# A change to a kernel

A Trainium2 kernel in raw Bass. Each change is traced through the code before it is run; then its result is given, and at the end why.

## The inputs

From the reference program:

~~~python
D_MODEL = 1024
BATCH = 1
SEQ = 512
DEPTH = 1
CHUNK = 64
EPS = 1e-6
D_MIX = D_MODEL
ATT_HEADS = 8
ATT_KV_HEADS = 2
ATT_HEAD_DIM = 64
ATT_REP = ATT_HEADS // ATT_KV_HEADS
WINDOW = 128
WIN_CHUNKS = WINDOW // CHUNK
ATT_WIDTH = ATT_HEADS * ATT_HEAD_DIM
KV_WIDTH = ATT_KV_HEADS * ATT_HEAD_DIM
SGU_WIDTH = D_MIX - ATT_WIDTH
SGU_GROUPS = 4
SGU_GROUP_DIM = SGU_WIDTH // SGU_GROUPS
SGU_LEN = 128
IN_WIDTH = ATT_WIDTH + 2 * KV_WIDTH + 2 * SGU_WIDTH
PEER_HEADS = 8
N_KEYS = 128
N_EXPERTS = N_KEYS * N_KEYS
PEER_TOPK = 16
D_KEY = 256
D_HALF = D_KEY // 2
PEER_TOKEN_BLOCK = 128
kernel_name = "hybrid_swa_sink_gmlp_peer_block"
_drawn_inputs = setup_inputs
def setup_inputs(seed: int = 0) -> dict:
    key = jax.random.key(seed)
    ks = jax.random.split(key, 20)
    D = D_MODEL
    nrm = lambda k, shape, s: jax.random.normal(k, shape, jnp.float32) * s
    gain = lambda k: 1.0 + nrm(k, (DEPTH, D), 0.05)
    return {
        "x": nrm(ks[0], (BATCH, SEQ, D), 1.0),
        "c": nrm(ks[1], (BATCH, D), 1.0),
        "w_ada": nrm(ks[2], (DEPTH, D, 6 * D), 0.5 * D ** -0.5),
        "b_ada": nrm(ks[3], (DEPTH, 6 * D), 0.01),
        "g_pre_mix": gain(ks[4]),
        "g_post_mix": gain(ks[5]),
        "g_pre_ffn": gain(ks[6]),
        "g_post_ffn": gain(ks[7]),
        "w_in": nrm(ks[8], (DEPTH, D, IN_WIDTH), D ** -0.5),
        "attn_sinks": nrm(ks[9], (DEPTH, ATT_HEADS), 1.0),
        "sgu_norm": 1.0 + nrm(ks[10], (DEPTH, SGU_WIDTH), 0.05),
        "sgu_w": nrm(ks[11], (DEPTH, SGU_GROUPS, SGU_LEN, SGU_LEN), SGU_LEN ** -0.5),
        "sgu_b": 1.0 + nrm(ks[12], (DEPTH, SGU_GROUPS, SGU_LEN), 0.1),
        "w_out": nrm(ks[13], (DEPTH, D_MIX, D), D_MIX ** -0.5),
        "peer_query": nrm(ks[14], (DEPTH, D, PEER_HEADS * D_KEY), D ** -0.5),
        "peer_keys": nrm(ks[15], (DEPTH, PEER_HEADS, 2, N_KEYS, D_HALF), D_HALF ** -0.5),
        "peer_down": nrm(ks[16], (DEPTH, N_EXPERTS, D), D ** -0.5),
        "peer_up": nrm(ks[17], (DEPTH, N_EXPERTS, D), D ** -0.5),
    }
def setup_inputs(seed=0):
    import zlib
    import numpy as np
    out = dict(_drawn_inputs(seed))
    spreads = {}
    factors = {'g_post_ffn': 4.136, 'attn_sinks': 4.288}
    for name, (base, spread) in spreads.items():
        noise = np.random.default_rng([zlib.crc32(name.encode()), seed]).standard_normal(out[name].shape)
        drawn = base * np.exp(spread * noise) if base else spread * noise
        out[name] = __import__('jax').numpy.asarray(drawn.astype(out[name].dtype))
    for name, factor in factors.items():
        out[name] = (out[name] * factor).astype(out[name].dtype)
    return out
~~~

## The kernel

This version passes the check below. Parts that the changes do not touch are left out, as marked.

~~~python
from contextlib import ExitStack
import concourse.bass as bass
from concourse import mybir
F32 = mybir.dt.float32
F32R = mybir.dt.float32r
U32 = mybir.dt.uint32
ALU = mybir.AluOpType
ACT = mybir.ActivationFunctionType
AXX = mybir.AxisListType.X
P = 128
D = 1024
T = 512
KT = D // P
# ... lines 14 to 18 left out
SGU = D - ATT
GROUPS = SGU // P
IN_W = ATT + 2 * KVW + 2 * SGU
K_AT, V_AT = ATT, ATT + KVW
U_AT, SV_AT = ATT + 2 * KVW, ATT + 2 * KVW + SGU
PH = 8
TOPK = 16
KEYS = 128
TILES = KEYS
EPS = 1e-6
LOWEST = -3.0e38
ADA_COLUMN_A = [2, 3, 0, 1]
ADA_ROW_1 = [4, 5]
ADA_COLUMN_B = [8, 9, 6, 7]
ADA_ROW_2 = [10, 11]
ADA_ORDER = ADA_COLUMN_A + ADA_ROW_1 + ADA_COLUMN_B + ADA_ROW_2
ADA_SLOTS, ADA_PIECES = 3, 4
SH1, SC1, SH2, SC2 = 0, 8, 24, 32
# ... lines 37 to 43 stand in the diff
HEAD_STEPS = 3 * 20 + 12
TB = 8
BY_ACT = 2
GB = NB - 1
TD = GB * P
PICKS = PH * TOPK
ROWS_16, ROWS_4 = 3, 8
AT_4 = ROWS_16 * TOPK
AT_1 = AT_4 + (ROWS_4 - ROWS_16) * 4
SUMS = AT_1 + TOPK - ROWS_4
OUTS = 2 * GB
IN_FRONT, PER_HEAD, AT_PICKS, BETWEEN = 4, 5, 10, 3
TURNS, AFTER = TD // (2 * TB), 4
PICKS_G = IN_FRONT + PER_HEAD * (PH - 1) + AT_PICKS
FIRST_G = PICKS_G + BETWEEN
AFTER_G = FIRST_G + TURNS
EARLY = AFTER_G + AFTER
# ... lines 61 to 63 left out
SLOTS = 3
# ... lines 65 to 67 left out
def rounds_plan():
    steps, late = [], 0
    for r in range(ROUNDS):
# ... lines 71 to 74 left out
        for half in range(2):
            if r:
                steps.append(("D", a + half))
            for _ in range((quota + 1 - half) // 2):
# ... lines 79 to 84 left out
UPS = [n for kind, n in PLAN if kind == "U"]
# ... lines 86 to 89 left out
AHEAD = 2
# ... lines 91 to 95 left out
DOTS_EARLY = DOTS_ROUTING + DOTS_TURNS
# ... lines 97 to 109 left out
def row_use(n):
    return sum(row_slot(m) == row_slot(n) for m in range(n + 1))
# ... lines 112 to 119 left out
    first = LAST_DOT + 2
# ... lines 121 to 125 left out
def ada_use(n):
    return sum(ada_slot(m) == ada_slot(n) for m in range(n + 1))
# ... lines 128 to 135 left out
    def wait(self, but=0):
# ... lines 137 to 151 left out
def build_block(nc, x, c, w_ada, b_ada, g_pre_mix, g_post_mix, g_pre_ffn, g_post_ffn, w_in, attn_sinks,
                sgu_norm, sgu_w, sgu_b, w_out, peer_query, peer_keys, peer_down, peer_up, down_t, keys_t, w_q, out):
    ctx = ExitStack()
    with ctx:
# ... lines 156 to 164 left out
        modc = kept("modc", [48])
        scale1 = kept("scale1", [KT])
# ... lines 167 to 173 left out
        hThi = Region(nc, x1_at, kept.at)("hThi", [KT, T], F32R)
# ... lines 175 to 195 left out
        hT = r("hT", [KT, T])
        hTlo = Region(nc, hT_at, r.at)("hTlo", [KT, T], F32R)
        w_in_at = r.at
        w_in_sb = r("w_in_sb", [KT, IN_W])
        w_lo = Region(nc, w_in_at, r.at)("w_lo", [KT, IN_W], F32R)
# ... lines 201 to 316 left out
        for k in range(2):
            r = Region(nc, stage_at + k * KEYS * CHUNK_T * 4, stage_at + (k + 1) * KEYS * CHUNK_T * 4)
            for g in range(2):
                gate[g].append(r(f"gate{g}_{k}", [CHUNKS, GSET, CHUNK_T]))
# ... lines 321 to 327 left out
        bank = [ctx.enter_context(nc.psum_tensor(f"bank{i}", [P, 512], F32)) for i in range(8)]
# ... lines 329 to 340 left out
        def w_part(i):
            if W_SV <= i < W_U:
                rows = slice(2 * (i - W_SV), 2 * (i - W_SV) + 2)
                return rows, slice(SV_AT, SV_AT + SGU), whi_sv[:, rows, :]
            rows = slice(0, KT)
            if i == W_K:
                return rows, slice(K_AT, K_AT + KVW), whi_k[:]
            if i == W_V:
                return rows, slice(V_AT, V_AT + KVW), whi_v[:]
            if i < W_V:
                return rows, slice((i - W_Q) * P, (i - W_Q + 1) * P), whi_q[i - W_Q][:]
            at = (i - W_U) * P
            return rows, slice(U_AT + at, U_AT + at + P), whi_u[:, :, at:at + P]
        def out_half(q, s):
            return slice(2 * q, 2 * q + 2), slice(s * 512, s * 512 + 512)
        def halves_of(b):
            return (1, 0) if b == NB - 1 else (0, 1)
        def mixed(b, s):
            return 2 * b + halves_of(b).index(s) + 1
# ... lines 360 to 368 left out
        ada_in = [[sem(f"ada_in{i}_{q}") for q in range(ADA_PIECES)] for i in range(ADA_SLOTS)]
# ... lines 370 to 375 left out
        gate_in = [[sem(f"gate_in{g}_{i}") for i in range(2)] for g in range(2)]
# ... lines 377 to 381 left out
        pe_rows, pe_wT, pe_ada, pe_h1, pe_z = (sem(n) for n in ("pe_rows", "pe_wT", "pe_ada", "pe_h1", "pe_z"))
# ... lines 383 to 388 left out
        act_hhi, act_w, dve_hlo, dve_w = (sem(n) for n in ("act_hhi", "act_w", "dve_hlo", "dve_w"))
        act_silu, act_ss, act_root, act_h1, act_z, act_sv = (
            sem(n) for n in ("act_silu", "act_ss", "act_root", "act_h1", "act_z", "act_sv"))
# ... lines 392 to 401 left out
        dve_ms, dve_rms1, dve_mod, dve_h1, dve_wT = (
            sem(n) for n in ("dve_ms", "dve_rms1", "dve_mod", "dve_h1", "dve_wT"))
# ... lines 404 to 417 left out
        def _(sp):
# ... lines 419 to 433 left out
            sp.dma_start(w_in_sb[:, :, ATT:U_AT], w_in_v[:, :, ATT:U_AT]).then_inc(w_kv_in, 16)
            sp.dma_start(w_in_sb[:, :, 0:ATT], w_q.rearrange("(k p) n -> p k n", p=P)).then_inc(w_q_in, 16)
# ... lines 436 to 441 left out
            sp.dma_start(w_in_sb[:, :, SV_AT:], w_in_v[:, :, SV_AT:]).then_inc(w_sv_in, 16)
            load_ada(5)
            load_ada(6)
            sp.dma_start(w_in_sb[:, :, U_AT:SV_AT], w_in_v[:, :, U_AT:SV_AT]).then_inc(w_u_in, 16)
# ... lines 446 to 534 left out
            for kind, n in PLAN:
# ... lines 536 to 541 left out
                elif u < TILES:
# ... lines 543 to 554 left out
            for n, b in enumerate((GB, 0, 1, 2)):
                for s in range(2):
                    half = slice(s * 512, s * 512 + 512)
# ... lines 558 to 561 left out
        def _(gp):
# ... lines 563 to 576 left out
            def split_wq(h, s):
                gp.wait_ge(act_wq, 2 * h + s + 1)
                gp.tensor_tensor(wqlo[s][:], wq[s][:], wqhi[s][:].bitcast(F32), ALU.subtract).then_inc(wq_lo, 1)
            def measure_hits(h):
# ... lines 581 to 585 left out
                for s in range(2):
                    gp.tensor_tensor(hit[s][:], pairf[h % 2][:, s].unsqueeze(3).broadcast_to([P, NB, TOPK, TOPK]),
                                     iota[:, 0:TOPK].unsqueeze(1).unsqueeze(1).broadcast_to([P, NB, TOPK, TOPK]),
                                     ALU.subtract).then_inc(pool_off, 1)
# ... lines 590 to 639 left out
        def _(act):
# ... lines 641 to 645 left out
            for b in range(NB):
                act.wait_ge(x_in[b], 16)
                act.activation(xn1[:, b, :], x1[:, b, :], ACT.Square, accum_out=ssq[:, b:b + 1]).then_inc(act_ss, 1)
            act.wait_ge(dve_ms, 1)
            act.activation(root[:, 0:NB], ssq[:, 0:NB], ACT.Sqrt).then_inc(act_root, 1)
            act.wait_ge(dve_rms1, 1)
            act.wait_ge(zeros_ok, 3)
            for b in range(NB):
                act.activation(xn1[:, b, :], x1[:, b, :], ACT.Identity, bias=kT[:, 0:1],
                               scale=root[:, b:b + 1]).then_inc(act_xn1, 1)
            def w_hi(i):
                rows_i, columns_i, hi = w_part(i)
                act.activation(hi, w_in_sb[:, rows_i, columns_i], ACT.Copy).then_inc(act_w, 1)
# ... lines 659 to 672 stand in the diff
                w_hi(i)
            act.wait_ge(pe_wT, 1)
            w_hi(W_V)
            def scores_out(b):
                if b >= 2:
                    act.wait_ge(pe_pt, 2 * b - 2)
                for s in range(2):
                    act.wait_ge(pe_s, 2 * b + s + 1)
                    act.activation(s_sb[b % 2][:, 4 * s:4 * s + 4, :].rearrange("p h k -> p (h k)"),
                                   bank[1 + s][:], ACT.Copy).then_inc(act_s, 1)
            def exps(b):
                act.wait_ge(dve_sub, 2 * b + 2)
                for k in range(HEADS):
                    act.activation(s_sb[b % 2][:, k, :], s_sb[b % 2][:, k, :], ACT.Exp, bias=amin[:, k:k + 1],
                                   accum_out=asum[:, k:k + 1]).then_inc(act_exp, 1)
                act.activation(asink[b % 2][:], asink[b % 2][:], ACT.Exp).then_inc(act_exp, 1)
            def transposed_out(b):
                if b >= 2:
                    act.wait_ge(pe_o, b - 1)
                for s in range(2):
                    act.wait_ge(pe_pt, 2 * b + s + 1)
                    act.activation(pT[b % 2][:, 4 * s:4 * s + 4, :].rearrange("p h k -> p (h k)"),
                                   bank[3 + s][:], ACT.Copy).then_inc(act_pt, 1)
            def attended_out(b):
                act.wait_ge(pe_o, b + 1)
# ... lines 698 to 703 stand in the diff
                    act.activation(kT[:, CHUNK:], got[:], ACT.Copy).then_inc(act_z, 1)
                elif m < Z_V:
                    act.activation(qT[:, m - Z_Q, :], got[:], ACT.Copy, scale=HD ** -0.5).then_inc(act_z, 1)
                elif m == Z_V:
                    act.activation(vT[:, CHUNK:], got[:], ACT.Copy).then_inc(act_z, 1)
                elif m == Z_VS:
                    act.activation(v[:].rearrange("p b n -> p (b n)"), got[:], ACT.Copy)
                    act.activation(vs[:].rearrange("p b n -> p (b n)"), bank[4][:], ACT.Copy).then_inc(act_z, 1)
                elif m < Z_U:
                    act.activation(sv[:, m - Z_SV, :], got[:], ACT.Gelu, accum_out=svsum[:, m - Z_SV:m - Z_SV + 1]).then_inc(act_z, 1)
                else:
                    act.activation(uT[:, m - Z_U, :], got[:], ACT.Gelu).then_inc(act_z, 1)
                if m == Z_Q + 1:
# ... lines 717 to 719 left out
                elif m == Z_V:
# ... lines 721 to 723 left out
                elif m == Z_SV:
                    scores_out(0)
                elif m == Z_SV + 1:
                    exps(0)
                    scores_out(1)
                elif m == Z_SV + 2:
                    transposed_out(0)
                    exps(1)
                elif m == Z_SV + 3:
                    attended_out(0)
                    scores_out(2)
                elif m == Z_U:
                    transposed_out(1)
                    exps(2)
                elif m == Z_U + 1:
                    attended_out(1)
                    scores_out(3)
                    for b in range(NB):
                        act.wait_ge(dve_center, b + 1)
                        if b:
                            act.wait_ge(act_sv, b)
                        act.activation(ajunk, sv[:, b, :], ACT.Square,
                                       accum_out=ssq[:, 4 + b:5 + b]).then_inc(act_sv, 1)
                elif m == Z_U + 2:
                    transposed_out(2)
# ... lines 749 to 764 stand in the diff
            out_hi(3, 1)
            act.wait_ge(act_o, NB)
            act.wait_ge(dve_sgu, GROUPS)
            heads_hi(0)
            heads_hi(1)
            for q in range(4):
                out_hi(q, 0)
            for b in range(2, NB):
                heads_hi(b)
            def weights_hi(h, halves, first=False):
                for s in halves:
                    act.wait_ge(wq_in[s], 16 * h + 16)
                    if not first:
                        act.wait_ge(pe_q, 2 * h - 1 + s)
                    act.activation(wqhi[s][:], wq[s][:], ACT.Copy).then_inc(act_wq, 1)
            def down_hi(n, s, first=False):
# ... lines 781 to 783 left out
                act.activation(dhi[s][:], down_tile(n)[:], ACT.Copy).then_inc(act_dhi, 1)
# ... lines 785 to 792 left out
            def queries_out(h, halves, first=False):
                for s in halves:
# ... lines 795 to 797 left out
                    act.activation(pqT[s][:], bank[1 + s][:], ACT.Copy).then_inc(act_q, 1)
            def scores_of_out(h, halves, first=False):
                for s in halves:
# ... lines 801 to 803 left out
                    act.activation(score[s][:].rearrange("p b k -> p (b k)"), bank[3 + s][:],
                                   ACT.Copy).then_inc(act_sc, 1)
            def hits_of(h, s):
# ... lines 807 to 810 left out
                act.activation(flat, flat, ACT.Relu, bias=ones[:, 0:1], scale=-1.0).then_inc(act_hit, 1)
# ... lines 812 to 827 left out
            def h2_hi(b):
                act.wait_ge(dve_htmp, KT * (b + 1))
                act.activation(h2hi[:, :, b * P:(b + 1) * P], htmp[b % 2][:], ACT.Copy).then_inc(act_h2, 1)
# ... lines 831 to 851 left out
            for s in range(2):
                act.wait_ge(pe_hn, s + 1)
                act.activation(h2nat[:, s * 512:s * 512 + 512], bank[3 + s][:], ACT.Copy).then_inc(act_hn, 1)
# ... lines 855 to 862 left out
            for h in range(1, PH):
# ... lines 864 to 873 left out
                if h == PH - 1:
                    act.wait_ge(dve_bsub, 1)
                    best_exp(slice(0, PH - 1))
# ... lines 877 to 885 left out
            best_exp(slice(PH - 1, PH))
# ... lines 887 to 891 left out
            for k in range(3):
                act.wait_ge(pe_pick, k + 1)
                act.activation(pickT[:, k, :], bank[4 + k][:, 0:TD], ACT.Copy).then_inc(act_pick, 1)
            act.wait_ge(act_pick, 3)
            act.wait_ge(dve_ids, PH)
            def hot_rows(m, u):
                for k in range(TB - BY_ACT, TB):
                    act.activation(onehot2[u][:, k, :], iota[:], ACT.Abs, bias=pickT[:, 1, m * TB + k:m * TB + k + 1],
                                   scale=-1.0).then_inc(act_away, 1)
                act.wait_ge(act_away, BY_ACT * (m + 1))
                own = onehot2[u][:, TB - BY_ACT:, :]
                act.activation(own, own, ACT.Relu, bias=ones[:, 0:1], scale=-1.0).then_inc(act_hot, 1)
            def gates_out(w, i, u):
                for s in range(2):
                    act.wait_ge(pe_g, 4 * (TURNS_C * w + i) + 2 * u + s + 1)
                    act.activation(
                        stage[w % 2][:, :, i * (2 * TB) + u * TB + 4 * s:i * (2 * TB) + u * TB + 4 * s + 4],
                        bank[1 + 2 * u + s][:].rearrange("p (t i) -> p i t", t=4),
                        ACT.Copy).then_inc(act_g, 1)
            def store_chunk(w, keys_1, signal):
                act.dma_start(gates_dram[w, :, keys_1, :], stage[w % 2][:, keys_1, :]).then_inc(signal, 16)
            def store_turns(w):
                act.wait_ge(act_g, (w + 1) * (CHUNK_T // 4))
                if w < CHUNKS - 1:
                    store_chunk(w, slice(0, KEYS), stored[w % 2])
                else:
                    store_chunk(w, slice(0, 16), stored_part[0])
                    store_chunk(w, slice(EARLY, EARLY + 16), stored_part[0])
                    store_chunk(w, slice(16, EARLY), stored_part[1])
                    store_chunk(w, slice(EARLY + 16, KEYS), stored_part[1])
# ... lines 922 to 937 left out
            def act_hi(u):
# ... lines 939 to 942 left out
                act.activation(ahi[j][:], gelu[j][:], ACT.Copy).then_inc(act_ahi, 1)
            def up_hi(u):
# ... lines 945 to 948 left out
                act.activation(uhi[j][:], up[j][:], ACT.Copy).then_inc(act_uhi, 1)
# ... lines 950 to 966 left out
            for k, (kind, n) in enumerate(PLAN):
# ... lines 968 to 971 left out
                elif u < TILES:
# ... lines 973 to 982 left out
            for b in range(GB):
                for s in range(2):
# ... lines 985 to 988 left out
                    if s == 0:
                        act.wait_ge(act_ss, NB + 3 * NB + 2 * b + 2)
                        act.activation(ssq[:, 24 + b:25 + b], ssq[:, 24 + b:25 + b], ACT.Identity, bias=eps[:],
                                       scale=1.0 / D).then_inc(act_half, 1)
                act.wait_ge(act_half, b + 1)
                act.wait_ge(act_ss, NB + 3 * NB + 2 * b + 3)
                act.activation(root[:, 16 + b:17 + b], ssq[:, 28 + b:29 + b], ACT.Sqrt, bias=ssq[:, 24 + b:25 + b],
                               scale=1.0 / D).then_inc(act_root, 1)
        @block.vector
        def _(ve):
            ch = Chain(ve, dve)
            def mean_square(dst, src, width):
                return ve.tensor_scalar(dst, src, 1.0 / width, EPS, ALU.mult, ALU.add)
# ... lines 1002 to 1004 left out
            def multiply_ada(n, between=None):
                if n >= 2:
                    ve.wait_ge(pe_ada, n - 1)
                a, dst = ada[ada_slot(n)], part[n % 2]
                for k in range(KT):
# ... lines 1010 to 1013 left out
                    if k < 2:
                        ch.mark(ve.tensor_scalar(dst[:, k, :], a[:, k, :], c_col[:, k:k + 1], None, ALU.mult))
# ... lines 1016 to 1018 left out
                    ch.mark(ve.scalar_tensor_tensor(out=dst[:, k % 2, :], in0=a[:, k, :], scalar=c_col[:, k:k + 1],
                                                    in1=dst[:, k % 2, :], op0=ALU.mult, op1=ALU.add))
                ch.wait()
                ve.tensor_tensor(dst[:, 0, :], dst[:, 0, :], dst[:, 1, :], ALU.add).then_inc(dve_ada, 1)
# ... lines 1023 to 1025 left out
            got = bank[6][:].rearrange("p (g i) -> p g i", g=GROUPS)
            ch.link(ve.tensor_copy(wT[0:CHUNK, :, :], got[0:CHUNK]))
            ve.tensor_copy(wT[CHUNK:P, :, CHUNK:P], got[CHUNK:P, :, CHUNK:P]).then_inc(dve_wT, 1)
            def w_low(i):
                rows_i, columns_i, hi = w_part(i)
                ve.wait_ge(act_w, i + 1)
                ve.tensor_tensor(w_lo[:, rows_i, columns_i], w_in_sb[:, rows_i, columns_i], hi.bitcast(F32),
                                 ALU.subtract).then_inc(dve_w, 1)
            def square_of_x():
                ve.wait_ge(act_ss, NB)
                mean_square(ssq[:, 0:NB], ssq[:, 0:NB], D).then_inc(dve_ms, 1)
            def add_bias(first):
                ch.mark(ve.tensor_tensor(modc[:, first:first + KT], bank[0][:, first:first + KT],
                                         columns[:, ROW_B + first:ROW_B + first + KT], ALU.add))
            def make_scale(dst, first, row_g):
                return ve.scalar_tensor_tensor(out=dst[:], in0=modc[:, first:first + KT], scalar=1.0,
                                               in1=columns[:, row_g:row_g + KT], op0=ALU.add, op1=ALU.mult)
# ... lines 1043 to 1051 stand in the diff
            ch.wait()
            make_scale(scale1, SC1, ROW_G1).then_inc(dve_mod, 1)
# ... lines 1054 to 1068 stand in the diff
                half = gg[:, s * 512:s * 512 + 512]
                ve.tensor_tensor(half, bank[7][:], half, ALU.add).then_inc(dve_gg, 1)
            def softmax_front(b):
                s = s_sb[b % 2]
                sink = asink[b % 2]
                ve.wait_ge(act_s, 2 * b + 2)
                if b == 0:
                    ch.link(ve.memset(s[0:CHUNK, :, 0:CHUNK], LOWEST))
                ch.link(ve.tensor_reduce(out=amax[:], in_=s[:], axis=AXX, op=ALU.max))
                ch.link(ve.tensor_tensor(amax[:], amax[:], sinks[:], ALU.max))
                ve.tensor_tensor(sink[:], sinks[:], amax[:], ALU.subtract).then_inc(dve_sub, 1)
                ve.tensor_scalar(amin[:], amax[:], -1.0, None, ALU.mult).then_inc(dve_sub, 1)
            def softmax_back(b):
# ... lines 1082 to 1086 left out
            def spatial(g):
                ve.wait_ge(pe_sgu, g + 1)
                ve.wait_ge(act_z, Z_U + g + 1)
                dst = catT[:, 4 + g, :]
                ch.link(ve.tensor_tensor(dst.rearrange("p (b i) -> p b i", b=NB),
                                         bank[SGU_BANKS[g]][:].rearrange("p (b i) -> p b i", b=NB),
                                         sgub[:, g].unsqueeze(1).broadcast_to([P, NB, P]), ALU.add))
                ve.tensor_tensor(dst, dst, uT[:, g, :], ALU.mult).then_inc(dve_sgu, 1)
            w_low(W_Q)
            w_low(W_Q + 1)
            w_low(W_Q + 2)
            multiply_ada(4)
            w_low(W_Q + 3)
            w_low(W_V)
# ... lines 1101 to 1104 left out
            for i in range(W_SV, W_U):
                w_low(i)
# ... lines 1107 to 1110 left out
            w_low(W_U)
            w_low(W_U + 1)
# ... lines 1113 to 1116 left out
            w_low(W_U + 2)
            w_low(W_U + 3)
# ... lines 1119 to 1122 left out
            ve.wait_ge(act_z, Z_U)
# ... lines 1124 to 1133 left out
            for b in range(NB):
                ve.scalar_tensor_tensor(out=sv[:, b, :], in0=sv[:, b, :], scalar=root[:, 4 + b:5 + b], in1=sgun[:],
                                        op0=ALU.mult, op1=ALU.mult).then_inc(dve_vn, 1)
            softmax_back(3)
            for g in range(GROUPS):
                spatial(g)
            def out_lo(q, s):
                rows_q, half = out_half(q, s)
                ve.wait_ge(act_w, W_PARTS + 4 * (1 - s) + q + 1)
                ve.tensor_tensor(wo_lo[:, rows_q, half], w_out_sb[:, rows_q, half], wo_hi[s][:, rows_q, :].bitcast(F32),
                                 ALU.subtract).then_inc(dve_w, 1)
            def heads_lo(b):
                tokens = slice(b * P, (b + 1) * P)
# ... lines 1147 to 1155 stand in the diff
                out_lo(q, 0)
            heads_lo(2)
            ve.wait_ge(gp_in, 32)
            ve.wait_ge(dve_gg, 4)
            for gg, gp in ((gg1, gp1), (gg2, gp2)):
                ch.mark(ve.tensor_tensor(gg[:], gg[:], gp[:], ALU.mult))
            def mix_norms(b, between=None):
                ve.wait_ge(act_ss, NB + 3 * b + 2)
                ch.link(ve.tensor_tensor(ssq[:, 16 + b:17 + b], ssq[:, 8 + 2 * b:9 + 2 * b], ssq[:, 9 + 2 * b:10 + 2 * b], ALU.add))
                mean_square(ssq[:, 16 + b:17 + b], ssq[:, 16 + b:17 + b], D).then_inc(dve_ms, 1)
                ve.wait_ge(act_root, 3 + 2 * b)
                ch.link(ve.reciprocal(root[:, 8 + b:9 + b], root[:, 8 + b:9 + b]))
                for s in range(2):
                    half = slice(s * 512, s * 512 + 512)
# ... lines 1170 to 1182 left out
            def h2_front(b, halves=(0, 1)):
                if b >= 2:
                    ve.wait_ge(dve_h2, b - 1)
                for j in (j for j in range(KT) if j // 4 in halves):
                    if j % 4 == 0:
                        ve.wait_ge(pe_h2, 2 * b + j // 4 + 1)
                    ve.tensor_scalar(htmp[b % 2][:, j, :], bank[5 + j // 4][:, (j % 4) * P:(j % 4 + 1) * P],
                                     scale2[:, j:j + 1], modc[:, SH2 + j:SH2 + j + 1], ALU.mult, ALU.add).then_inc(dve_htmp, 1)
            def h2_lo(b):
                block = slice(b * P, (b + 1) * P)
# ... lines 1193 to 1195 left out
                ve.tensor_tensor(h2lo[:, :, block], htmp[b % 2][:], h2hi[:, :, block].bitcast(F32),
                                 ALU.subtract).then_inc(dve_h2, 1)
            def down_lo(n, s):
                ve.wait_ge(act_dhi, n + 1)
                ve.tensor_tensor(dlo[s][:], down_tile(n)[:], dhi[s][:].bitcast(F32), ALU.subtract).then_inc(dve_dlo, 1)
# ... lines 1201 to 1208 left out
            def query_lo(s):
                ve.wait_ge(act_wq, s + 1)
                ve.tensor_tensor(wqlo[s][:], wq[s][:], wqhi[s][:].bitcast(F32), ALU.subtract).then_inc(wq_lo, 1)
# ... lines 1212 to 1231 left out
            def top16(values, found, places, between):
                for half in range(2):
                    k = slice(8 * half, 8 * half + 8)
                    for b in range(NB):
                        if half == 1:
                            after_the_list(b)
                        elif b == 0:
# ... lines 1239 to 1250 left out
            def next_lo():
                nonlocal next_low
                down_lo(next_low, next_low % 2)
                next_low += 1
            def no_lo():
                pass
            def row_op(n):
# ... lines 1258 to 1262 left out
                elif n == PICKS:
# ... lines 1264 to 1283 left out
            def sums(h, between):
                ch.wait()
                for at, a, a_end, wide in ((0, 0, ROWS_16, TOPK), (AT_4, ROWS_16, ROWS_4, 4), (AT_1, ROWS_4, TOPK, 1)):
                    tall = a_end - a
                    last = ve.tensor_tensor(
# ... lines 1289 to 1297 left out
            def picks_of(h):
# ... lines 1299 to 1312 left out
                ch.link(ve.scalar_tensor_tensor(out=start[:], in0=a, scalar=float(TOPK), in1=start[:],
                                                op0=ALU.mult, op1=ALU.min))
                ch.link(ve.scalar_tensor_tensor(out=start[:], in0=a, scalar=float(AT_1 - ROWS_4), in1=start[:],
                                                op0=ALU.add, op1=ALU.min))
                ve.tensor_tensor(b, place[:], start[:], ALU.subtract).then_inc(dve_pair, 1)
            def best_sub(heads):
                wide = heads.stop - heads.start
                first = best[:, :, heads, 0:1].broadcast_to([P, NB, wide, TOPK])
                ve.tensor_tensor(pick[:, 2, :, heads, :], best[:, :, heads, :], first, ALU.subtract).then_inc(dve_bsub, 1)
            next_lo()
            for h in range(PH):
                last = h == PH - 1
                if last:
# ... lines 1326 to 1334 stand in the diff
                        expert_numbers(h - 2)
                sums(h, next_lo if last else no_lo)
                if last:
                    next_lo()
                    select(h - 1)
                    expert_numbers(h - 1)
                next_lo()
                picks_of(h)
                if not last:
                    next_lo()
                if FIRST_DOTS <= h < PH - 1:
                    for n in range(DOTS_HEAD * (h - FIRST_DOTS), DOTS_HEAD * (h + 1 - FIRST_DOTS)):
                        row_op(n)
                if last:
                    best_sub(slice(PH - 1, PH))
                next_lo()
                if h == 0:
                    next_lo()
                if not last:
                    assert next_low == lows_by_head(h), h
            next_lo()
# ... lines 1356 to 1360 left out
            next_lo()
            next_lo()
# ... lines 1363 to 1366 left out
            next_lo()
# ... lines 1368 to 1378 left out
            for u in range(2):
                hot_rows(u, u)
                if u == 0:
                    next_lo()
# ... lines 1383 to 1393 left out
            def activations(u):
                j = u % SLOTS
                got = gelu[j] if UPS[u] < EARLY else gel[UPS[u] % 2]
                if UPS[u] < EARLY:
                    ve.wait_ge(gel_in[j], 16 * sum(UPS[m] < EARLY for m in range(j, u + 1, SLOTS)))
# ... lines 1399 to 1404 left out
                ve.tensor_tensor(gelu[j][:].rearrange("p (w t) -> p w t", w=CHUNKS),
                                 got[:].rearrange("p (w t) -> p w t", w=CHUNKS),
                                 gate[g][k % 2][:, :, UPS[u] % GSET, :], ALU.mult).then_inc(dve_act, 1)
            def act_lo(u):
                j = u % SLOTS
                ve.wait_ge(act_ahi, u + 1)
                ve.tensor_tensor(alo[j][:], gelu[j][:], ahi[j][:].bitcast(F32), ALU.subtract).then_inc(dve_alo, 1)
            def up_lo(u):
                j = u % SLOTS
                ve.wait_ge(act_uhi, u + 1)
                ve.tensor_tensor(ulo[j][:], up[j][:], uhi[j][:].bitcast(F32), ALU.subtract).then_inc(dve_ulo, 1)
# ... lines 1416 to 1426 left out
            u, done = AHEAD, DOTS_EARLY
            for k, (kind, n) in enumerate(PLAN):
                if kind == "U" and u < TILES:
                    activations(u)
                for m in range(done, rows_by_step(k)):
                    row_op(m)
                    done = m + 1
                if kind == "D" and n + 2 < TILES:
                    down_lo(n + 2, n % 2)
                elif kind == "U" and u < TILES:
                    parts_lo(u)
                    u += 1
            assert done == ROW_OPS
            def residual(b, weighed, at):
                for s in range(2):
                    half = slice(s * 512, s * 512 + 512)
# ... lines 1443 to 1451 left out
            for b in range(GB):
# ... lines 1453 to 1455 left out
                for s in range(2):
                    half = slice(s * 512, s * 512 + 512)
# ... lines 1458 to 1464 left out
        def _(pe):
# ... lines 1466 to 1472 left out
            def ada_chunk(n):
                pe.wait_ge(dve_ada, n + 1)
                if n in (4, 5, 10, 11):
                    if n != 4:
                        pe.wait_ge(dve_gg, {5: 1, 10: 2, 11: 3}[n])
                    last = pe.matmul(bank[7][:], ones[:], part[n % 2][:, 0, :], start=True, stop=True)
                else:
                    for j in range(4):
                        col = 4 * ADA_ORDER[n] + j
                        last = pe.matmul(bank[0][:, col:col + 1], part[n % 2][:, 0, j * P:(j + 1) * P],
                                         ones[:, 0:1], start=True, stop=True)
                last.then_inc(pe_ada, 1)
            def transpose_x(j):
                for b in range(NB):
                    last = pe.transpose(bank[H1_BANKS[j]][:, b * P:(b + 1) * P], xn1[:, b, j * P:(j + 1) * P], ident[:])
                last.then_inc(pe_h1, 1)
            for n in range(2):
                ada_chunk(n)
            pe.wait_ge(act_xn1, NB)
            pe.wait_ge(dve_wT, 1)
            for j in range(4):
                transpose_x(j)
            ada_chunk(2)
            for j in range(4, KT - 1):
                transpose_x(j)
            ada_chunk(3)
            def scores(b):
                if b >= 1:
                    pe.wait_ge(act_s, 2 * b)
                for s in range(2):
                    side = slice(s * HD, (s + 1) * HD)
                    for j in range(4):
                        for q in range(2):
                            at = b * P + q * CHUNK
                            last = pe.matmul(bank[1 + s][q * CHUNK:(q + 1) * CHUNK, j * P:(j + 1) * P],
                                             qT[side, j, at:at + CHUNK], kT[side, at:at + P], start=True, stop=True)
                    last.then_inc(pe_s, 1)
            def transpose_probs(b):
                pe.wait_ge(dve_p, b + 1)
                if b >= 1:
                    pe.wait_ge(act_o, b)
                for s in range(2):
# ... lines 1515 to 1520 left out
                    for q in range(2):
                        last = pe.matmul(bank[3][(h % 2) * HD:(h % 2 + 1) * HD, (h // 2) * P + q * CHUNK:(h // 2) * P + (q + 1) * CHUNK],
                                         (v if q else vs)[:, b, (h // 4) * HD:(h // 4 + 1) * HD],
                                         pT[b % 2][:, h, q * CHUNK:(q + 1) * CHUNK], start=True, stop=True)
                last.then_inc(pe_o, 1)
            def mix_positions(g):
                pe.wait_ge(dve_vn, NB)
                if g == 2:
                    pe.wait_ge(dve_sgu, 1)
                for b in range(NB):
                    last = pe.matmul(bank[SGU_BANKS[g]][:, b * P:(b + 1) * P], sv[:, b, g * P:(g + 1) * P], wT[:, g, :],
                                     start=True, stop=True)
                last.then_inc(pe_sgu, 1)
# ... lines 1534 to 1550 stand in the diff
                lo = w_lo[:, :, columns_i]
                pe.wait_ge(dve_w, i + 1)
# ... lines 1553 to 1558 stand in the diff
                tokens = slice(b * P, (b + 1) * P)
                lo = w_lo[:, :, SV_AT:SV_AT + SGU]
                for k in range(KT):
                    if b == 0 and k % 2 == 0:
                        pe.wait_ge(dve_w, W_SV + k // 2 + 1)
                    pe.matmul(got[:], hThi[:, k, tokens], whi_sv[:, k, :], start=k == 0, stop=False)
# ... lines 1565 to 1577 stand in the diff
                    last = feature_product(got, W_V)
                elif m >= Z_U:
                    last = feature_product(got, W_U + m - Z_U)
                elif m >= Z_SV:
                    last = token_product(got, m - Z_SV)
                else:
                    pe.wait_ge(act_z, Z_VS)
                    for to, at in ((got, CHUNK), (bank[4], 0)):
                        for b in range(NB):
                            last = pe.transpose(to[:, b * P:(b + 1) * P], vT[:, at + b * P:at + (b + 1) * P], ident[:])
                last.then_inc(pe_z, 1)
                if m in Z_ADA and m != Z_U + 1:
                    ada_chunk(Z_ADA[m])
                if m == Z_SV:
                    pe.wait_ge(act_z, Z_SV)
                    scores(0)
                elif m == Z_SV + 1:
                    scores(1)
                elif m == Z_SV + 2:
                    transpose_probs(0)
                elif m == Z_SV + 3:
                    attend(0)
                    scores(2)
                elif m == Z_U:
                    transpose_probs(1)
                elif m == Z_U + 1:
                    attend(1)
                    scores(3)
                    ada_chunk(Z_ADA[m])
                elif m == Z_U + 2:
                    transpose_probs(2)
                elif m == Z_U + 3:
                    attend(2)
            pe.wait_ge(act_z, Z_JOBS - 1)
            mix_positions(0)
            pe.wait_ge(act_s, 2 * NB)
            mix_positions(1)
            transpose_probs(3)
            mix_positions(2)
            pe.wait_ge(act_z, Z_JOBS)
            mix_positions(3)
# ... lines 1619 to 1627 left out
            def mix_out(b, s):
                tokens, half = slice(b * P, (b + 1) * P), slice(s * 512, s * 512 + 512)
                got = bank[1 + 2 * (b % 2) + s]
# ... lines 1631 to 1634 left out
                for k in range(KT):
                    if b < 2 and k % 2 == 0:
                        pe.wait_ge(dve_w, W_PARTS + 4 * (1 - s) + k // 2 + 1)
                    pe.matmul(got[:], cat_hi[b][:, k, :], wo_hi[s][:, k, :], start=k == 0, stop=False)
                    pe.matmul(got[:], cat_hi[b][:, k, :], wo_lo[:, k, half], start=False, stop=False)
                    last = pe.matmul(got[:], low[:, k, :], wo_hi[s][:, k, :], start=False, stop=k == KT - 1)
# ... lines 1641 to 1750 left out
            def up_part(j, q, first=False, last=False):
                got = bank[1 + q]
                tokens, half = slice((q // 2) * P, (q // 2 + 1) * P), slice((q % 2) * 512, (q % 2) * 512 + 512)
                pe.matmul(got[:], ahi[j][:, tokens], uhi[j][:, half], start=first, stop=False)
                pe.matmul(got[:], ahi[j][:, tokens], ulo[j][:, half], start=False, stop=False)
                return pe.matmul(got[:], alo[j][:, tokens], uhi[j][:, half], start=False, stop=last)
            def multiply_up(u):
                pe.wait_ge(dve_alo, u + 1)
                pe.wait_ge(dve_ulo, u + 1)
                for q in range(OUTS):
                    done = up_part(u % SLOTS, q, first=u == 0)
                done.then_inc(pe_u, 1)
            def multiply_last_ups():
# ... lines 1764 to 1766 left out
                for b in range(GB):
                    for q in (2 * b, 2 * b + 1):
                        for u in last:
                            done = up_part(u % SLOTS, q, last=u == last[1])
                        done.then_inc(pe_y, 1)
            pe.wait_ge(act_g, TD // 4)
            u = 0
            for kind, n in PLAN:
                if kind == "D":
                    multiply_down(n, n % 2)
                elif u < TILES - 2:
# ... lines 1778 to 1799 left out
~~~

## The check

Each version is built for the chip and then run in the instruction-level simulator with its race detector on. The run must end, and the outputs must be finite and agree with the reference within bounds. A version can fail by a data race, a semaphore race, a deadlock, NaN or inf, wrong values, a read of memory that it has not written, or a refusal by the build. The simulator fills memory that was never written with NaN and refuses most reads of bytes that still belong to an earlier tile.

## Change 1, to the kernel above

~~~diff
--- before.py
+++ after.py
@@ -37,7 +37,8 @@
 ROW_C, ROW_B, ROW_G1, ROW_G2, VECS = 0, 8, 56, 64, 72
 Z_K, Z_Q, Z_V, Z_VS, Z_SV, Z_U, Z_JOBS = 0, 1, 5, 6, 7, 11, 15
 Z_BANKS = [6, 5, 1, 2, 3] + [5, 6] * 5
-H1_BANKS = [5, 6, 1, 2, 3, 4, 7, 5]
+H1_BANKS = [6, 5, 1, 2, 3, 4, 7, 5]
+H1_DVE = (0, 2, 4)
 SGU_BANKS = [5, 2, 5, 6]
 Z_ADA = {2: 4, 5: 5, 6: 6, 7: 7, 9: 8, 10: 9, 11: 10, 12: 11}
 W_K, W_Q, W_V, W_SV, W_U, W_PARTS = 0, 1, 5, 6, 10, 14
@@ -659,14 +660,24 @@
             act.wait_ge(w_kv_in, 16)
             w_hi(W_K)
             act.wait_ge(dve_mod, 1)
-            for j in range(0, KT, 2):
-                act.wait_ge(pe_h1, j + 2)
-                act.activation(hT[:, j + 1, :], bank[H1_BANKS[j + 1]][:], ACT.Identity,
-                               bias=modc[:, SH1 + j + 1:SH1 + j + 2], scale=scale1[:, j + 1:j + 2]).then_inc(act_h1, 1)
-                act.wait_ge(dve_h1, j // 2 + 1)
+            def strip(j, dst):
+                return act.activation(dst[:, j, :], bank[H1_BANKS[j]][:], ACT.Identity,
+                                      bias=modc[:, SH1 + j:SH1 + j + 1], scale=scale1[:, j:j + 1])
+            def strip_hi(j):
+                if j in H1_DVE:
+                    act.wait_ge(dve_h1, H1_DVE.index(j) + 1)
+                else:
+                    act.wait_ge(act_h1, j - sum(i < j for i in H1_DVE) + 1)
                 act.activation(hThi[:, j, :], hT[:, j, :], ACT.Copy).then_inc(act_hhi, 1)
-                act.wait_ge(act_h1, j // 2 + 1)
-                act.activation(hThi[:, j + 1, :], hT[:, j + 1, :], ACT.Copy).then_inc(act_hhi, 1)
+            act.wait_ge(pe_h1, 1)
+            strip(0, hThi).then_inc(act_hhi, 1)
+            for j in range(1, KT):
+                if j not in H1_DVE:
+                    act.wait_ge(pe_h1, j + 1)
+                    strip(j, hT).then_inc(act_h1, 1)
+                    if j - 1 in H1_DVE and j > 1:
+                        strip_hi(j - 1)
+                    strip_hi(j)
             act.wait_ge(w_q_in, 16)
             act.wait_ge(dve_ada, 4)
             for i in range(W_Q, W_V):
@@ -698,6 +709,8 @@
                 act.activation(catT[:, 0:4, b * P:(b + 1) * P],
                                bank[3][:].rearrange("p (h q) -> p h q", h=4), ACT.Copy).then_inc(act_o, 1)
             for m in range(Z_JOBS):
+                if m == Z_U + 3:
+                    attended_out(2)
                 act.wait_ge(pe_z, m + 1)
                 got = bank[Z_BANKS[m]]
                 if m == Z_K:
@@ -749,16 +762,14 @@
                     act.wait_ge(dve_ms, 2)
                     act.activation(root[:, 4:8], ssq[:, 4:8], ACT.Sqrt).then_inc(act_root, 1)
                     exps(3)
-                elif m == Z_U + 3:
-                    attended_out(2)
             def out_hi(q, s):
                 rows_q, half = out_half(q, s)
                 act.activation(wo_hi[s][:, rows_q, :], w_out_sb[:, rows_q, half], ACT.Copy).then_inc(act_w, 1)
             def heads_hi(b):
                 act.activation(cat_hi[b][:], catT[:, :, b * P:(b + 1) * P], ACT.Copy).then_inc(act_cat, 1)
             act.wait_ge(w_out_in, 32)
+            transposed_out(3)
             out_hi(0, 1)
-            transposed_out(3)
             out_hi(1, 1)
             out_hi(2, 1)
             attended_out(3)
@@ -1043,9 +1054,15 @@
             multiply_ada(1, between=square_of_x)
             ve.wait_ge(act_root, 1)
             ve.reciprocal(root[:, 0:NB], root[:, 0:NB]).then_inc(dve_rms1, 1)
+            def key_low(first, signal):
+                _, columns_i, hi = w_part(W_K)
+                rows_i = slice(first, first + KT // 2)
+                ve.tensor_tensor(w_lo[:, rows_i, columns_i], w_in_sb[:, rows_i, columns_i], hi[:, rows_i, :].bitcast(F32),
+                                 ALU.subtract).then_inc(signal, 1)
             for n in range(2, 4):
                 multiply_ada(n)
-            w_low(W_K)
+            ve.wait_ge(act_w, W_K + 1)
+            key_low(0, dve_hlo)
             ve.wait_ge(pe_ada, 4)
             add_bias(SC1)
             add_bias(SH1)
@@ -1054,15 +1071,21 @@
             ve.wait_ge(dve_mod, 1)
             def h1_lo(j):
                 ve.wait_ge(act_hhi, j + 1)
+                if j == 0:
+                    ve.wait_ge(dve_h1, 1)
                 ve.tensor_tensor(hTlo[:, j, :], hT[:, j, :], hThi[:, j, :].bitcast(F32), ALU.subtract).then_inc(dve_hlo, 1)
-            for j in range(0, KT, 2):
+            def h1_strip(j):
                 ve.wait_ge(pe_h1, j + 1)
                 ve.tensor_scalar(hT[:, j, :], bank[H1_BANKS[j]][:], scale1[:, j:j + 1],
                                  modc[:, SH1 + j:SH1 + j + 1], ALU.mult, ALU.add).then_inc(dve_h1, 1)
-                if j:
-                    h1_lo(j - 2)
-                    h1_lo(j - 1)
-            for j in range(KT - 2, KT):
+            h1_strip(0)
+            h1_strip(2)
+            h1_lo(0)
+            h1_lo(1)
+            h1_strip(4)
+            h1_lo(2)
+            key_low(KT // 2, dve_w)
+            for j in range(3, KT):
                 h1_lo(j)
             def gate_half(n, gg, s):
                 ve.wait_ge(pe_ada, n + 1)
@@ -1147,9 +1170,10 @@
                 ve.wait_ge(act_cat, b + 1)
                 ve.tensor_tensor(cat_lo[:, :, tokens] if b else cat_lo0[:], catT[:, :, tokens], cat_hi[b][:].bitcast(F32),
                                  ALU.subtract).then_inc(dve_cat, 1)
-            for q in range(4):
+            for q in range(3):
                 out_lo(q, 1)
             heads_lo(0)
+            out_lo(3, 1)
             heads_lo(1)
             ve.wait_ge(pe_mix, 1)
             for q in range(4):
@@ -1326,9 +1350,11 @@
                     best_sub(slice(0, PH - 1))
                 for s in range(2):
                     ve.wait_ge(act_sc, 2 * h + s + 1)
+                    if last and s:
+                        next_lo()
                     top16(lambda b: score[s][:, b, :], lambda b: top[:, s, b, :], lambda b: topi[:, s, b, :],
                           next_lo if last and s else no_lo)
-                    if h or s:
+                    if (h or s) and not (last and s):
                         next_lo()
                     if h >= 2 and s == 1 - last:
                         select(h - 2)
@@ -1534,17 +1560,19 @@
             def key_product(got):
                 _, columns_i, hi = w_part(W_K)
                 lo = w_lo[:, :, columns_i]
-                pe.wait_ge(dve_w, W_K + 1)
+                pe.wait_ge(dve_hlo, 1)
                 for k in range(KT):
                     pe.wait_ge(act_hhi, k + 1)
+                    if k == KT // 2:
+                        pe.wait_ge(dve_w, W_K + 1)
                     if k == 2:
                         transpose_x(KT - 1)
                     pe.matmul(got[:], hi[:, k, :], hThi[:, k, :], start=k == 0, stop=False)
                     pe.matmul(got[:], lo[:, k, :], hThi[:, k, :], start=False, stop=False)
                     if k:
-                        pe.wait_ge(dve_hlo, k)
+                        pe.wait_ge(dve_hlo, k + 1)
                         pe.matmul(got[:], hi[:, k - 1, :], hTlo[:, k - 1, :], start=False, stop=False)
-                pe.wait_ge(dve_hlo, KT)
+                pe.wait_ge(dve_hlo, KT + 1)
                 return pe.matmul(got[:], hi[:, KT - 1, :], hTlo[:, KT - 1, :], start=False, stop=True)
             def feature_product(got, i):
                 _, columns_i, hi = w_part(i)
@@ -1553,6 +1581,17 @@
                 for k in range(KT):
                     pe.matmul(got[:], hi[:, k, :], hThi[:, k, :], start=k == 0, stop=False)
                     pe.matmul(got[:], hi[:, k, :], hTlo[:, k, :], start=False, stop=False)
+                    done = pe.matmul(got[:], lo[:, k, :], hThi[:, k, :], start=False, stop=k == KT - 1)
+                return done
+            def first_query_product(got):
+                _, columns_i, hi = w_part(W_Q)
+                lo = w_lo[:, :, columns_i]
+                pe.wait_ge(act_w, W_Q + 1)
+                for k in range(KT):
+                    pe.matmul(got[:], hi[:, k, :], hThi[:, k, :], start=k == 0, stop=False)
+                    pe.matmul(got[:], hi[:, k, :], hTlo[:, k, :], start=False, stop=False)
+                pe.wait_ge(dve_w, W_Q + 1)
+                for k in range(KT):
                     done = pe.matmul(got[:], lo[:, k, :], hThi[:, k, :], start=False, stop=k == KT - 1)
                 return done
             def token_product(got, b):
@@ -1565,13 +1604,15 @@
                     pe.matmul(got[:], hThi[:, k, tokens], lo[:, k, :], start=False, stop=False)
                     done = pe.matmul(got[:], hTlo[:, k, tokens], whi_sv[:, k, :], start=False, stop=k == KT - 1)
                 return done
-            pe.wait_ge(act_h1, 1)
+            pe.wait_ge(dve_h1, 1)
             for m in range(Z_JOBS):
                 if m >= 5:
                     pe.wait_ge(act_z, max(m - 4, 2) if m < Z_SV else m - 1)
                 got = bank[Z_BANKS[m]]
                 if m == Z_K:
                     last = key_product(got)
+                elif m == Z_Q:
+                    last = first_query_product(got)
                 elif m < Z_V:
                     last = feature_product(got, W_Q + m - Z_Q)
                 elif m == Z_V:
~~~

### Trace

1. Hunks, in order.
- `H1_BANKS` swaps its first two entries (6, 5, 1, 2, 3, 4, 7, 5). `H1_DVE = (0, 2, 4)` is new.
- ACT: `strip(0, hThi)` goes straight from PSUM to `hThi`. Strips 1, 3, 5, 6, 7 go to `hT`. Semaphores: `pe_h1`, `dve_h1`, `act_h1`, `act_hhi`.
- ACT: `attended_out(2)` moves before the `pe_z` wait of m = 14; `transposed_out(3)` moves before `out_hi(0, 1)`.
- DVE: `w_low(W_K)` splits into two `key_low` halves, signalling `dve_hlo` and `dve_w`. The `h1_strip`/`h1_lo` order is new.
- DVE: `heads_lo(0)` goes before `out_lo(3, 1)`. One `next_lo` of the last head moves before `top16`.
- PE: `key_product` counts shift, `first_query_product` is new, and the wait before the jobs becomes `dve_h1`.

2. ACT counts. j=0 gives `act_hhi` 1. j=1: `strip(1)` gives `act_h1` 1, and `strip_hi(1)` waits 1-1+1 = 1. j=3: `act_h1` 2, `strip_hi(2)` waits `dve_h1` 2, and `strip_hi(3)` waits 3-2+1 = 2. j=5: `strip_hi(4)` waits `dve_h1` 3, and `strip_hi(5)` waits 5-3+1 = 3. j=6 and j=7 wait 4 and 5. The copies reach `act_hhi` 8 in index order, and every wait names the increment it needs.

3. DVE counts. `key_low(0, dve_hlo)` makes `dve_hlo` 1, and `h1_lo(j)` makes it j+2. PE wants `hTlo[k-1]` after `pe.wait_ge(dve_hlo, k + 1)`: k=1 needs 2 (lo 0), k=4 needs 5 (lo 3), and the last waits KT+1 = 9 (lo 7). All match. `key_low(KT // 2, dve_w)` makes `dve_w` 1 before `w_low(W_Q)` makes it 2, so later `dve_w` counts keep their meaning. Rows 0..3 of the low key weights are covered by `dve_hlo` 1, rows 4..7 by the wait at k = 4.

4. Can this part deadlock? PE issues transposes 0..6 and ada chunks 2 and 3, which need `dve_ada` 4 at most; DVE finishes those multiplies before its strips. DVE then runs strip 0, strip 2, lo 0, lo 1 (`act_hhi` 2, needing `pe_h1` 2), strip 4, lo 2 (`act_hhi` 3, needing `dve_h1` 2), then the second key half. PE at k = 2 needs `act_hhi` 3 and issues transpose 7, which frees the last ACT strip. No cycle.

5. Same-engine reads and overlays. `hTlo` starts at `hT_at`, so `h1_lo(j)` overwrites `hT[j]`. For j ≥ 1 the reader `strip_hi(j)` is complete at `act_hhi` j+1. For j = 0, ACT never reads `hT[0]`, and DVE's own write is covered by `ve.wait_ge(dve_h1, 1)`. `hThi` lies over `x1`: the direct write waits `pe_h1` 1, PE waited `act_xn1` NB first, so all reads of `x1` for `xn1` are complete. `w_lo` lies over `w_in_sb`; `act_w` 1 was waited for before either half.

6. PSUM producers against readers. Bank 6 first holds the `wT` source; PE waits `dve_wT` 1 before `transpose_x(0)`. `key_product` reuses bank 6 only after `dve_h1` 1 and `act_hhi` 1, so both readers are done. Bank 5: transpose 7 comes after `act_hhi` 3, hence after ACT's strip 1. The first query product comes after `act_hhi` 8, hence after strip 7. Banks 1, 2, 3, 4 and 7 are freed by the same chain. Writes are safe against both readers.

7. What orders the two readers of bank 6 against each other? ACT issues `act.wait_ge(pe_h1, 1)` then `strip(0, hThi)`, reading `bank[6]` over 128 partitions and 512 columns. DVE issues `ve.wait_ge(pe_h1, j + 1)` with j = 0 and then `ve.tensor_scalar(hT[:, 0, :], bank[6]...)` over the same bank. Earlier, ACT waits `dve_mod` 1 and so does DVE: both are released by the same pair of events. ACT does not wait `dve_h1` 1 before this strip, and DVE waits `act_hhi` first in `h1_lo(0)`, after its strips. Nothing separates the two reads. The Trainium skill's PSUM page counts a ScalarE read beside a VectorE read in one bank and quadrant as a collision, with wrong data for the readers. Before the change each H1 bank use had a single reader engine. This is an unordered bank conflict, almost sure to overlap in time.

8. Values of chunk 0. ACT computes scale and bias in fp32 and rounds into `hThi`; DVE forms the same expression for `hT`. A last-bit difference enters `hTlo` as a true remainder of the DVE value, so precision holds. The operands are ordinary SBUF and PSUM ones, legal for both engines.

9. First query product: `act_w` 2 covers the high part, `dve_w` 2 the low, and `hTlo` is complete from `dve_hlo` 9. Nine-bit sums aside, the 24 matmuls form one group, with start at the first and stop at the last.

10. `attended_out(2)` before `pe_z` 15 waits `pe_o` 3. PE's job 14 waits `act_z` 13, already given by m = 12, so PE reaches `attend(2)` without ACT's job 14. `transposed_out(2)` ran at m = 13. The head of `attend` is left out; its printed lines show no wait on `act_z` 15. No cycle appears.

11. `transposed_out(3)` before `out_hi(0, 1)` needs `pe_pt` 8. PE gets there through `act_z` 14, `dve_vn`, `act_s` 8, `dve_p` 4 and `act_o` 3, none of which needs the output weight copies. DVE's `out_lo` comes later. Fine.

12. `heads_lo(0)` needs `act_cat` 1, given after `out_hi(3, 1)` on ACT. `out_lo(3, 1)` keeps its `dve_w` place (18) and `dve_cat` keeps its order. The place of `cat_lo0` is left out.

13. The last head's `next_lo` keeps the total number of calls: one added, one skipped. It waits for `act_dhi` slightly earlier. The ACT lines of that head are largely left out, and no printed wait closes a cycle.

14. Weighing: counts, overlays and the moved blocks hold. The one unclosed place is step 7, the simultaneous ACT and DVE reads of bank 6. No bytes are modified, so a detector that looks only at pairs with a write would let it through; one that applies the bank rule flags it. The forecast is a bank conflict, with real doubt.

Verdict before the run: it fails with a data race (chance of passing: 48 in 100).

### Result

The version failed with a data race.

~~~text
PsumBankConflict: PSUM bank conflict (core 0): DVE READ(bank6) and the earlier Activation READ(bank6) both use PSUM bank 6, partitions 0-31, and nothing orders them: the earlier instruction is Activation instruction #15 and engine DVE is only synchronized with Activation instructions through #14.
Prior Instruction I-2726 : ACT Activation wait:S[pe_h1]>=1 out=[dt.float32r@hThi_61_set:[[4096, 128], [1, 512]]] in=[dt.float32@bank6_set:[[512, 128], [1, 512]], dt.float32@modc_53_set:[[48, 128], [1, 1]], dt.float32@scale1_54_set:[[8, 128], [1, 1]], 0] func=ActivationFunctionType.Identity  update:S[act_hhi]++1
Current Instruction I-5260 : DVE TensorScalarPtr wait:S[pe_h1]>=1 out=[dt.float32@hT_72_set:[[4096, 128], [1, 512]]] in=[dt.float32@bank6_set:[[512, 128], [1, 512]], dt.float32@scale1_54_set:[[8, 128], [1, 1]], dt.float32@modc_53_set:[[48, 128], [1, 1]]] op0=AluOpType.mult reverse0=False op1=AluOpType.add reverse1=False apply_transpose=False is_tensor_scalar_addr=False is_scalar_tensor_tensor=False is_tensor_tensor_scan=False negate_second_output=False  update:S[dve_h1]++1
~~~

## Trying a fix

Step 7 found this fault: I-2726 is `strip(0, hThi)` and I-5260 is `h1_strip(0)`, both released by `dve_mod` 1. A repair that keeps both bank 6 reads must order them. Making DVE wait for `act_hhi` 1 keeps ACT's direct write to `hThi` free of any DVE wait.

~~~diff
--- before.py
+++ after.py
@@ -1079,4 +1079,5 @@
                 ve.tensor_scalar(hT[:, j, :], bank[H1_BANKS[j]][:], scale1[:, j:j + 1],
                                  modc[:, SH1 + j:SH1 + j + 1], ALU.mult, ALU.add).then_inc(dve_h1, 1)
+            ve.wait_ge(act_hhi, 1)
             h1_strip(0)
             h1_strip(2)
~~~

`act_hhi` 1 is given by the completed `strip(0, hThi)`, so DVE reads bank 6 only afterwards. ACT reaches it through `dve_mod` 1 and `pe_h1` 1, both independent of the DVE strips, so no cycle arises. PE still waits for `dve_h1` 1 and `act_hhi` 1 before reusing bank 6. Every other H1 strip has one reader. The remaining risk is a fault at a left-out line, such as another wait on `dve_hlo` or the place of `cat_lo0`. Chance of passing: 86 in 100.

The patched version passed the check.

The pass confirms that `ve.wait_ge(act_hhi, 1)` orders the two reads of bank 6; the patched version was not run on a chip. It cures the fault and gives up that overlap; `h1_strip(2)` waits too, though it reads bank 1. ACT could wait for `dve_h1` 1 before `strip(0, hThi)` instead; that was not run. The write is not "free of any DVE wait": `act.wait_ge(dve_mod, 1)` stands before it. The moved blocks were not tested alone.

## Why change 1 failed

The deciding rule is on the Trainium skill's PSUM page and in the message: two engines in one bank and quadrant must be ordered, reads included. In the passing kernel DVE alone read the even chunks and ACT the odd ones.

A chip would be harmed if the reads overlap, as is likely when `dve_mod` 1 releases both: the page measured ScalarE and VectorE reads colliding, with wrong data and error 1004. This kernel was not run on a chip.

The trace in hindsight. The forecast was right, and step 7 decided it. The result settles the doubt in step 14 whether two reads alone are flagged: they are. Step 7's "almost sure to overlap" is a likelihood, which no run measured. Its "after its strips" is too wide: `h1_lo(0)` stands after strips 0 and 2 but before `h1_strip(4)`; only strip 0 matters for bank 6. Step 10 left the head of `attend` open, step 12 the place of `cat_lo0`, and step 13 rested partly on omitted ACT lines. The patched version keeps those moves and passed, so the check found no fault in them.

To carry over. When a change lets two engines access one PSUM bank in the same quadrant, reads included, check that a completion wait, direct or through other engines, orders the two accesses. A shared wait on the producer orders neither reader against the other.
